# A change to a kernel

A Trainium2 kernel in raw Bass. Each change is traced through the code before it is run; then its result is given, and at the end why.

## The inputs

From the reference program:

~~~python
D_MODEL = 1024
BATCH = 1
SEQ = 1024
DEPTH = 1
HEAD_DIM = 64
GDN_HEADS = 6
GDN_DIM = GDN_HEADS * HEAD_DIM
GDN_CONV = 4
GDN_CHUNK = 64
NSA_HEADS = 6
NSA_KV_HEADS = 2
NSA_GROUP = NSA_HEADS // NSA_KV_HEADS
NSA_DIM = NSA_HEADS * HEAD_DIM
NSA_KV_DIM = NSA_KV_HEADS * HEAD_DIM
CMP_STRIDE = 16
CMP_LEN = 2 * CMP_STRIDE
SEL_BLOCK = 64
SEL_TOPK = 8
WINDOW = 512
Q_BLOCK = 128
CONV_CH = 256
CONV_WIDTH = 31
MIX_DIM = GDN_DIM + NSA_DIM + CONV_CH
D_FF = 2816
FFN_CONV = 3
ROPE_THETA = 10000.0
EPS = 1e-6
NEG = -1e30
FORCE = 1e4
SPLIT_SIZES = (GDN_DIM, GDN_DIM, GDN_DIM, GDN_DIM, GDN_HEADS, GDN_HEADS,
               NSA_DIM, NSA_KV_DIM, NSA_KV_DIM, NSA_KV_DIM, NSA_KV_DIM, NSA_KV_DIM, NSA_KV_DIM,
               3 * NSA_HEADS, 2 * CONV_CH)
IN_DIM = sum(SPLIT_SIZES)
kernel_name = "hybrid_gdn_nsa_conformer_block"
_drawn_inputs = setup_inputs
def setup_inputs(seed: int = 0) -> dict:
    key = jax.random.key(seed)
    ks = jax.random.split(key, 26)
    f32 = jnp.float32
    nrm = lambda k, shape, sc: jax.random.normal(k, shape, f32) * sc
    gain = lambda k, n: 1.0 + 0.05 * jax.random.normal(k, (DEPTH, n), f32)
    dt = jnp.exp(jax.random.uniform(ks[10], (DEPTH, GDN_HEADS), f32, math.log(1e-3), math.log(1e-1)))
    return {
        "x": jax.random.normal(ks[0], (BATCH, SEQ, D_MODEL), f32),
        "positions": (jnp.arange(SEQ, dtype=jnp.int32)[None, :]
                      + jax.random.randint(ks[1], (BATCH, 1), 0, SEQ, dtype=jnp.int32)),
        "norm_mix_pre": gain(ks[2], D_MODEL),
        "norm_mix_post": gain(ks[3], D_MODEL),
        "norm_ffn_pre": gain(ks[4], D_MODEL),
        "norm_ffn_post": gain(ks[5], D_MODEL),
        "w_in": nrm(ks[6], (DEPTH, D_MODEL, IN_DIM), D_MODEL ** -0.5),
        "w_out": nrm(ks[7], (DEPTH, MIX_DIM, D_MODEL), MIX_DIM ** -0.5),
        "gdn_conv_w": nrm(ks[8], (DEPTH, GDN_CONV, 3 * GDN_DIM), GDN_CONV ** -0.5),
        "gdn_a_log": jnp.log(jax.random.uniform(ks[9], (DEPTH, GDN_HEADS), f32, 1.0, 16.0)),
        "gdn_dt_bias": dt + jnp.log(-jnp.expm1(-dt)),
        "gdn_norm_g": gain(ks[11], HEAD_DIM),
        "nsa_cmp_wk": nrm(ks[12], (DEPTH, CMP_LEN, HEAD_DIM, HEAD_DIM), (CMP_LEN * HEAD_DIM) ** -0.5),
        "nsa_cmp_wv": nrm(ks[13], (DEPTH, CMP_LEN, HEAD_DIM, HEAD_DIM), (CMP_LEN * HEAD_DIM) ** -0.5),
        "nsa_cmp_pe_k": nrm(ks[14], (DEPTH, CMP_LEN, HEAD_DIM), 0.02),
        "nsa_cmp_pe_v": nrm(ks[15], (DEPTH, CMP_LEN, HEAD_DIM), 0.02),
        "cc_dw_w": nrm(ks[16], (DEPTH, CONV_WIDTH, CONV_CH), CONV_WIDTH ** -0.5),
        "cc_dw_b": nrm(ks[17], (DEPTH, CONV_CH), 0.02),
        "cc_ln_g": gain(ks[18], CONV_CH),
        "cc_ln_b": nrm(ks[19], (DEPTH, CONV_CH), 0.02),
        "ffn_w_up": nrm(ks[20], (DEPTH, D_MODEL, 2 * D_FF), D_MODEL ** -0.5),
        "ffn_conv_w": nrm(ks[21], (DEPTH, FFN_CONV, 2 * D_FF), FFN_CONV ** -0.5),
        "ffn_w_down": nrm(ks[22], (DEPTH, D_FF, D_MODEL), D_FF ** -0.5),
    }
def setup_inputs(seed=0):
    import zlib
    import numpy as np
    out = dict(_drawn_inputs(seed))
    spreads = {}
    factors = {'nsa_cmp_pe_k': 22.322, 'nsa_cmp_pe_v': 4.584, 'cc_dw_b': 3.027, 'cc_ln_b': 5.28}
    for name, (base, spread) in spreads.items():
        noise = np.random.default_rng([zlib.crc32(name.encode()), seed]).standard_normal(out[name].shape)
        drawn = base * np.exp(spread * noise) if base else spread * noise
        out[name] = __import__('jax').numpy.asarray(drawn.astype(out[name].dtype))
    for name, factor in factors.items():
        out[name] = (out[name] * factor).astype(out[name].dtype)
    return out
~~~

## The kernel

This version passes the check below. Parts that the changes do not touch are left out, as marked.

~~~python
import math
from contextlib import ExitStack
import numpy as np
import concourse.bass as bass
from concourse import mybir
F32 = mybir.dt.float32
BF16 = mybir.dt.bfloat16
I32 = mybir.dt.int32
ACT = mybir.ActivationFunctionType
ALU = mybir.AluOpType
AX = mybir.AxisListType
P = 128
S = 1024
D = 1024
NT = S // P
KD = D // P
HD = 64
GH = 6
GDIM = GH * HD
CH = 64
NH = 6
KV = 2
GRP = NH // KV
STRIDE = 16
CLEN = 32
NCMP = S // STRIDE - 1
# ... lines 27 to 41 left out
CM_BLOCKS = [(C_CU, 512), (C_GQ, 384), (C_GK, 384), (C_GV, 384), (C_NKC, 256)]
TM_BLOCKS = [(C_GZ, GDIM + 2 * GH), (C_NKS, 512), (C_NQ, NH * HD + 3 * NH)]
# ... lines 44 to 47 left out
    def view(self, at, shape, dtype=F32):
        words = int(np.prod(shape)) * (1 if dtype in (F32, I32) else 2) // (1 if dtype in (F32, I32) else 4)
        v = self.arena[:, at:at + words]
        if dtype != F32:
            v = v.bitcast(dtype)
        if len(shape) > 1:
            names = " ".join(f"d{i}" for i in range(len(shape)))
            v = v.rearrange(f"p ({names}) -> p {names}", **{f"d{i}": n for i, n in enumerate(shape)})
        return v
def bc(ap, dim, n):
    v = ap.unsqueeze(dim)
    shape = list(v.shape)
    shape[dim] = n
    return v.broadcast_to(shape)
class Count:
    def __init__(self, sem):
        self.sem, self.n = sem, 0
    def up(self, ins):
        ins.then_inc(self.sem, 1)
        self.n += 1
        return ins
    def settle(self, eng):
        eng.wait_ge(self.sem, self.n)
# ... lines 71 to 76 left out
BLOCKS = CM_BLOCKS + TM_BLOCKS
NCM = len(CM_BLOCKS)
# ... lines 79 to 82 left out
LEVELS = 6
# ... lines 84 to 217 left out
def build(nc, a, out, scratch):
    ctx = ExitStack()
    with ctx:
        sem_names = {}
        def sem(name):
            if name not in sem_names:
                sem_names[name] = ctx.enter_context(nc.semaphore(name))
            return sem_names[name]
# ... lines 226 to 229 left out
        R = Regions(arena)
        psum = ctx.enter_context(nc.psum_tensor("psum", [P, 8, 512], F32))
        hT_hi = R.view(0, [KD, S], BF16)
        hT_lo = R.view(4096, [KD, S], BF16)
        wst = [R.view(8192 + 1024 * c, [2, 512]) for c in range(4)]
        wb_hi = [R.view(12288 + 4096 * s, [KD, 512], BF16) for s in range(2)]
        wb_lo = [R.view(12288 + 4096 * s + 2048, [KD, 512], BF16) for s in range(2)]
# ... lines 237 to 251 left out
        at = [50272]
# ... lines 253 to 295 left out
        Ic = small([CH])
# ... lines 297 to 310 left out
        m1 = [8192]
        def mix1(shape, dtype=F32):
            w = int(np.prod(shape)) // (2 if dtype == BF16 else 1)
            v_ = R.view(m1[0], shape, dtype)
            m1[0] += w
            assert m1[0] <= 20480, m1
            return v_
        m2 = [40032]
        def mix2(shape, dtype=F32):
            w = int(np.prod(shape)) // (2 if dtype == BF16 else 1)
            v_ = R.view(m2[0], shape, dtype)
            m2[0] += w
            assert m2[0] <= 50272, m2
            return v_
        Umask = mix1([CH])
        SL = mix1([P])
        strict = mix1([CH])
        Ucum = mix1([P])
        half_ones = [mix1([P]) for _ in range(2)]
        blk_of = mix1([S], BF16)
        cmask = mix1([NT, CH], BF16)
        nm = mix1([LEVELS, CH])
        assert m1[0] <= 10240
        ctok = R.view(44128, [NT, CCH])
        cact = R.view(46176, [2, S])
# ... lines 336 to 355 stand in the diff
        mtmp = sq2.rearrange("p h d -> p (h d)").rearrange("p (h c) -> p h c", h=3)
        vcbd = mix1([3, P])
        kdec = [mix2([GH, HD]) for _ in range(2)]
# ... lines 359 to 365 stand in the diff
        oacc = mix2([NH, HD])
        otmp = mix2([NH, HD])
        mtmp_n = otmp.rearrange("p h d -> p (h d)").rearrange("p (h c) -> p h c", h=3)
        csc = mix2([NH, CH])
        cmpg = mix2([NSLC, NSLC])
        cmpe = mix2([NSLC, NSLC])
# ... lines 372 to 436 left out
        def conf_act(act):
# ... lines 438 to 445 left out
            act.activation(mix_hi[:, 6:8, :], cact, ACT.Copy).then_inc(sem("cc_hi"), 1)
        nsa_pt = [s for s in MIX if s[0] in ("Nq", "Nc2", "Nidx", "NT", "No")]
        def pt_use(step):
            return nsa_pt.index(step)
        nsa_slot = [s for s in nsa_pt if s[0] in ("Nc2", "NT")]
        def pts(step):
# ... lines 452 to 460 stand in the diff
            sp.dma_start(alog, a["gdn_a_log"][0].partition_broadcast(P)).then_inc(sem("gp_in"), 16)
            sp.wait_ge(sem("wc_zero"), 2)
            for w, dst, name in (("nsa_cmp_wk", wck, "wck_in"), ("nsa_cmp_wv", wcv, "wcv_in")):
                if dst is wcv:
                    sp.wait_ge(sem("wc_zero"), 4)
                for kv in range(KV):
                    r = slice(HD * kv, HD * kv + HD)
                    sp.dma_start(dst[r, :, HD * kv:HD * kv + HD], a[w][0].rearrange("l d e -> d l e")).then_inc(sem(name), 16)
# ... lines 469 to 472 left out
        def mixer_constants(pool, own, part):
# ... lines 474 to 478 left out
            if part == 0:
                pool.wait_ge(sem("w_hi"), 4 * len(BLOCKS))
                pool.wait_ge(sem("w_lo"), 4 * len(BLOCKS))
# ... lines 482 to 539 left out
        def mixer_pool(pool):
# ... lines 541 to 545 left out
            pool.tensor_tensor(mix_lo[:, 6:8, :], cact, mix_hi[:, 6:8, :], ALU.subtract).then_inc(sem("cc_lo"), 1)
# ... lines 547 to 552 left out
            o = kc[0:NCMP].rearrange("p (h e d) -> p h e d", h=2, e=2)
            c_ = vn.rearrange("p h d -> p (h d)")[0:NCMP, 0:P].rearrange("p (h e d) -> p h e d", h=2, e=2)
# ... lines 555 to 562 stand in the diff
                pool.wait_ge(sem("g_n"), 2 * t + 2)
                scaled(kb, kn, beta, t).then_inc(sem("g_kq"), 1)
                scaled(qg, qn, EG, t).then_inc(sem("g_kq"), 1)
                pool.wait_ge(sem("g_kq"), 2 * t + 2)
                scaled(kbg, kb, EG, t).then_inc(sem("g_kk2"), 1)
# ... lines 568 to 570 left out
            def A3a(t):
                if t:
                    pool.wait_ge(sem("g_uwm"), 2 * t)
# ... lines 574 to 587 stand in the diff
            def C2(t):
                pool.wait_ge(sem("c_hi"), t + 1)
                tok = slice(t * P, (t + 1) * P)
                pool.tensor_tensor(mix_lo[:, 0:3, tok], mtmp, mix_hi[:, 0:3, tok], ALU.subtract).then_inc(sem("m_lo"), 1)
            def Nc1(t):
                if t == 0:
                    pool.wait_ge(sem("n_pcn"), 1)
                    pool.affine_select(out=csc, in_=csc, compare_op=ALU.is_ge, fill=0.0, base=-(CLEN - 1),
# ... lines 596 to 599 left out
            def Nc3(t):
                add(t, 0)
            def Ne(t, kind):
                if kind == 0:
                    add(t, 1)
            def No(t):
                pool.wait_ge(sem("n_hi"), t + 1)
                tok = slice(t * P, (t + 1) * P)
                pool.tensor_tensor(mix_lo[:, 3:6, tok], mtmp_n, mix_hi[:, 3:6, tok], ALU.subtract).then_inc(sem("mn_lo"), 1)
# ... lines 609 to 615 stand in the diff
                    steps[step[0]](*step[1:])
        def mixer_act(act):
            flat = lambda x: x.rearrange("p h d -> p (h d)")
# ... lines 619 to 625 left out
            act.activation(stat_c, zab[:, :, GDIM + GH:], ACT.Exp, scale=-1.0).then_inc(sem("gp_e"), 1)
# ... lines 627 to 630 left out
            for c in range(2):
                for par, rows in enumerate((LO, HI)):
                    src = psum[rows, 4, 128 + 64 * c:176 + 64 * c].rearrange("p (t h e) -> p t h e", t=NT, e=2)[:, :, :, par]
                    act.activation(EGL[rows, :, c, :], src, ACT.Exp).then_inc(sem("gp_exp"), 1)
# ... lines 635 to 637 left out
            for p, kv in ((0, 0), (1, 0), (2, 1)):
                act.activation(vcbd[0:NCMP, p, 0:HD], vc[:, HD * kv:HD * kv + HD], ACT.Copy).then_inc(sem("vc_out"), 1)
# ... lines 640 to 650 stand in the diff
                act.wait_ge(sem("g_ss"), t + 1)
                act.activation(rs, ss, ACT.Ln, bias=eps_c).then_inc(sem("g_ln"), 1)
                act.wait_ge(sem("g_ln"), t + 1)
                act.activation(rs, rs, ACT.Exp, scale=-0.5).then_inc(sem("g_rs"), 1)
            def A2a(t):
                act.wait_ge(sem("g_t1"), 2 * t + 2)
# ... lines 657 to 665 stand in the diff
            def X(t, l):
                act.wait_ge(sem("g_Xm"), 4 * t + l)
                act.activation(flat(Xc), psum[:, 1, 0:GDIM], ACT.Copy).then_inc(sem("g_X"), 1)
            def XT(t, l):
                act.wait_ge(sem("g_Tm"), LEVELS * t + l + 1)
                act.activation(flat(Tc), psum[:, 0, 0:GDIM], ACT.Copy).then_inc(sem("g_Tc"), 1)
            def A4(t):
                act.wait_ge(sem("g_uwm"), 2 * t + 1)
                act.activation(flat(uu[t % 2]), psum[:, 0, 0:GDIM], ACT.Copy).then_inc(sem("g_uw"), 1)
                act.wait_ge(sem("g_uwm"), 2 * t + 2)
                act.activation(flat(nwT[t % 2]), psum[:, 1, 0:GDIM], ACT.Copy, scale=-1.0).then_inc(sem("g_uw"), 1)
            def C1(t):
                act.wait_ge(sem("b_o"), t + 1)
                if t:
                    act.wait_ge(sem("m_lo"), t)
                act.activation(flat(sq2), psum[:, 3, 0:GDIM], ACT.Square).then_inc(sem("c_sq"), 1)
# ... lines 682 to 686 left out
            def C2(t):
                act.wait_ge(sem("c_tp"), t + 1)
                tok = slice(t * P, (t + 1) * P)
                act.activation(flat(mtmp), psum[:, 2, 0:GDIM], ACT.Copy, scale=gng).then_inc(sem("c_m"), 1)
                act.wait_ge(sem("c_m"), t + 1)
                act.activation(mix_hi[:, 0:3, tok], mtmp, ACT.Copy).then_inc(sem("c_hi"), 1)
            def Nq(t):
                act.wait_ge(sem("n_ptm"), pt_use(("Nq", t)) + 1)
                ps = psum[:, 6, 0:GDIM].rearrange("p (g c) -> p g c", g=GRP)
                act.activation(qpad[LO, 0], ps[LO], ACT.Copy).then_inc(sem("n_q"), 1)
                act.activation(qpad[HI, 1], ps[HI], ACT.Copy).then_inc(sem("n_pt"), 1)
            def Nc1(t):
# ... lines 699 to 718 left out
                act.activation(pts(("NT", t, kind, h, n))[:, 0:(b1 - b0) * P], psum[:, 6, 0:(b1 - b0) * P], ACT.Copy).then_inc(sem("n_pt"), 1)
            def No(t):
# ... lines 721 to 725 left out
            def WO(c):
                act.wait_ge(*late(f"wo_st{c % 4}", 16 * (c // 4 + 1)))
                act.activation(wo_hi[:, c], wo_st[c % 4], ACT.Copy).then_inc(late("wo_hi")[0], 1)
            run(dict(WO=WO, A1a=A1a, A1s=A1s, A2a=A2a, A2b=A2b, A3a=A3a, X=X, XT=XT, A4=A4, C1=C1, C1s=C1s, C2=C2, Nq=Nq, Nc1=Nc1, Nc2=Nc2,
                     Nidx=Nidx, Ns=Ns, NT=NT_, No=No))
        def mixer_dve(v):
            flat = lambda x: x.rearrange("p h d -> p (h d)")
            own = Count(sem("dve_own2"))
            def then(ins):
                own.up(ins)
                own.settle(v)
# ... lines 737 to 745 left out
            v.scalar_tensor_tensor(out=g3, in0=g3, scalar=-1.0, in1=bc(alog, 1, NT), op0=ALU.mult, op1=ALU.mult).then_inc(sem("graw"), 1)
            then(v.tensor_scalar(stat_c, stat_c, 1.0, None, ALU.add))
            then(v.reciprocal(beta.rearrange("p (t h) -> p t h", h=GH), stat_c))
            then(v.tensor_scalar(gate, gate, 1.0, None, ALU.add))
            then(v.reciprocal(gate, gate))
            v.wait_ge(sem("kc_mm"), 1)
            ps = psum[0:NCMP, 6, 0:P].rearrange("p (c d) -> p c d", d=32)
            for tab, dst in ((cos_t, vn), (sin_t, on)):
# ... lines 754 to 762 stand in the diff
            def A1n(t):
                v.wait_ge(sem("g_rs"), t + 1)
                v.scalar_tensor_tensor(out=qn, in0=psum[:, 0, 0:GDIM].rearrange("p (h d) -> p h d", h=GH), scalar=HD ** -0.5,
                                       in1=bc(rs[:, 0:GH], 2, HD), op0=ALU.mult, op1=ALU.mult).then_inc(sem("g_n"), 1)
                v.tensor_tensor(kn, psum[:, 1, 0:GDIM].rearrange("p (h d) -> p h d", h=GH), bc(rs[:, GH:], 2, HD), ALU.mult)\
                    .then_inc(sem("g_n"), 1)
            def A1b(t):
                v.wait_ge(sem("g_v"), t + 1)
                v.tensor_tensor(vb, psum[:, 0, 0:GDIM].rearrange("p (h d) -> p h d", h=GH),
# ... lines 772 to 808 stand in the diff
                v.wait_ge(sem("b_vm"), n + 1)
                v.tensor_tensor(flat(vn)[rows], psum[rows, 2, 0:GDIM], flat(uu[t % 2])[rows], ALU.add).then_inc(sem("b_vn"), 1)
                v.wait_ge(sem("b_o1"), n + 1)
                then(v.tensor_tensor(Sbd, Sbd, bc(EGL[:, t, c], 2, P), ALU.mult))
            def B2(t, c):
                n = 2 * t + c
                v.wait_ge(sem("b_dm"), n + 1)
                ps = psum[:, 2, 0:GDIM].rearrange("p (h c) -> p h c", h=3)
                for rows in (LO, HI):
                    v.tensor_tensor(Sbd[rows, :, rows], Sbd[rows, :, rows], ps[rows, :, rows], ALU.add).then_inc(sem("b_S"), 1)
            def C1r(t):
                v.wait_ge(sem("c_sq"), t + 1)
                v.tensor_reduce(ss2, sq2, AX.X, ALU.add).then_inc(sem("c_ss"), 1)
            def C1n(t):
                v.wait_ge(sem("c_rs"), t + 1)
                v.tensor_tensor(on, psum[:, 3, 0:GDIM].rearrange("p (h d) -> p h d", h=GH), bc(rs2, 2, HD), ALU.mult).then_inc(sem("c_on"), 1)
            gates = gate.rearrange("p t (h k) -> p t h k", k=3)
            heads = lambda ap: ap.rearrange("p (h d) -> p h d", h=NH)
            def Nc1(t):
                v.wait_ge(sem("n_cm"), t + 1)
                ps = heads(psum[:, 4, 0:GDIM])
# ... lines 830 to 832 left out
                v.tensor_tensor(csc, ps, bc(cmx, 2, CH), ALU.subtract).then_inc(sem("n_csc"), 1)
            def Nc1b(t):
# ... lines 835 to 838 left out
            def Nc3(t):
# ... lines 840 to 873 left out
            def Ne(t, kind):
                v.wait_ge(sem("n_exp"), s_use(t, kind, NH - 1) + 1)
                then(v.reciprocal(coef, psums[:, NH * kind:NH * kind + NH]))
                then(v.tensor_tensor(coef, coef, gates[:, t, :, 1 + kind], ALU.mult))
                v.wait_ge(sem("n_om"), 3 * t + (1 if kind else 3))
                o = heads(psum[:, 7, 0:GDIM])
                if kind:
                    if t:
                        v.wait_ge(sem("n_ptm"), pt_use(("No", t - 1)) + 1)
                    v.tensor_tensor(oacc, o, bc(coef, 2, HD), ALU.mult).then_inc(sem("n_oc"), 1)
# ... lines 884 to 890 stand in the diff
            pe.wait_ge(sem("cc_tok"), NT)
            for cat, w, bank, name, out_ in ((kcat, wck, 6, "wck_in", "kc_mm"), (vcat, wcv, 7, "wcv_in", "vc_mm")):
                pe.wait_ge(sem(name), 32)
                for l in range(CLEN):
                    lhs = cat[:, l // STRIDE, l:l + STRIDE * (NCMP - 1) + 1:STRIDE]
                    ins = pe.matmul(psum[0:NCMP, bank, 0:P], lhs, w[:, l], start=(l == 0), stop=(l == CLEN - 1))
# ... lines 897 to 911 left out
            flat = lambda x: x.rearrange("p h d -> p (h d)")
# ... lines 913 to 920 left out
            def A1b(t):
                pe.wait_ge(sem("g_n"), 2 * t + 2)
                tok = slice(t * P, (t + 1) * P)
# ... lines 924 to 926 left out
            def A2a(t):
                blocks(1, flat(kn), "g_t1")
                pe.wait_ge(sem("g_vb"), t + 1)
                pe.wait_ge(sem("g_kq"), 2 * t + 2)
                blocks(0, flat(kb), "g_t1")
# ... lines 932 to 992 stand in the diff
                rows = (LO, HI)[c]
                pe.wait_ge(sem("g_uw"), 2 * t + 2)
                if n:
# ... lines 996 to 998 left out
                for p in range(3):
                    ins = pe.matmul(psum[rows, 2, p * P:(p + 1) * P], nwT[t % 2][:, p, rows], Sbd[:, p], start=True, stop=True)
# ... lines 1001 to 1003 left out
                for p in range(3):
                    ins = pe.matmul(psum[rows, 3, p * P:(p + 1) * P], qgT[t % 2][:, p, rows], Sbd[:, p], start=(p == 0), stop=True,
                                    skip_group_check=True)
                ins.then_inc(sem("b_o1"), 1)
            def B2(t, c):
                rows = (LO, HI)[c]
                pe.wait_ge(sem("b_vn"), 2 * t + c + 1)
                for p in range(3):
                    ins = pe.matmul(psum[:, 2, p * P:(p + 1) * P], flat(kdec[t % 2])[rows, p * P:(p + 1) * P],
# ... lines 1013 to 1023 stand in the diff
                blocks(2, flat(on), "c_tp")
            def pt_free(step):
# ... lines 1026 to 1033 left out
            def Nc1(t):
# ... lines 1035 to 1059 left out
            def Nc3(t):
# ... lines 1061 to 1072 left out
            def Ns(t, kind, h):
# ... lines 1074 to 1082 left out
                for c0 in range(k0, k1, 4):
                    c1 = min(c0 + 4, k1)
                    bank = 4 + (c0 - k0) // 4
# ... lines 1086 to 1090 left out
                    if sel:
                        ins = pe.matmul(o, selT[0:NSLC, kv], blk_of[0:NSLC, c0 * P:c1 * P], start=False, stop=True,
                                    skip_group_check=True)
# ... lines 1094 to 1098 left out
            def NT_(t, kind, h, n):
# ... lines 1100 to 1103 left out
                k0, _ = key_blocks(t, kind)
# ... lines 1105 to 1108 left out
            def NV(t, kind, h, n):
# ... lines 1110 to 1116 left out
                for b in range(b0, b1):
                    ins = pe.matmul(psum[:, 7, h * HD:(h + 1) * HD], pts(("NT", t, kind, h, n))[:, (b - b0) * P:(b - b0 + 1) * P],
                                    vsw[:, b, kind, kv * HD:kv * HD + HD], start=(h == 0 and b == k0), stop=True,
                                    skip_group_check=True)
                if h == NH - 1 and b1 == k1:
                    ins.then_inc(sem("n_om"), 1)
            def No(t):
# ... lines 1124 to 1128 left out
            run(dict(A1a=A1a, A1b=A1b, A2a=A2a, A2b=A2b, A3a=A3a, A3b=A3b, M=M, X=X, XT=XT, A4=A4, B1=B1, B2=B2, B3=B3,
                     C2=C2, Nq=Nq, Nc1=Nc1, Nc2=Nc2, Nc3=Nc3, Nidx=Nidx, Ns=Ns, NT=NT_, NV=NV, No=No))
# ... lines 1131 to 1308 left out
        def up_dve(v):
            taps = pcol[:, PC_FCONV:PC_FCONV + 6 * NF].rearrange("p (l j) -> p l j", j=NF)
            def body(i, first):
                for s in range(2):
# ... lines 1313 to 1318 left out
                    for g in range(2):
                        ps = up_ps[s][:, g]
# ... lines 1321 to 1423 left out
        def down_pe(pe):
# ... lines 1425 to 1441 left out
            for m in range(2):
# ... lines 1443 to 1445 left out
                    for s in range(2):
                        step(2 * i + s, s, m, "")
                if m == 0:
# ... lines 1449 to 1454 stand in the diff
        def silu(act, c):
            act.wait_ge(sem("conv_done"), c + 1)
            act.activation(qkvT[:, c], qkvT[:, c], ACT.Silu).then_inc(sem("qkv_ready"), 1)
        def kt_copy(act, t):
            act.wait_ge(sem("kT_done"), t + 1)
            act.activation(kT2[:, :, t * P:(t + 1) * P],
                           tp_ps[t % 2][:, 0:256].rearrange("p (w c) -> p w c", w=2), ACT.Copy).then_inc(sem("kT_out"), 1)
        def h_gain(v, t):
# ... lines 1463 to 1465 left out
            ps = cm_ps[t % 2].rearrange("p (k c) -> p k c", k=KD)
            v.tensor_tensor(x_hg[t % 2], ps, bc(pcol[:, PC_GMIX:PC_GMIX + KD], 2, P), ALU.mult).then_inc(sem("h_gained"), 1)
# ... lines 1468 to 1477 left out
        def _(sp):
# ... lines 1479 to 1491 left out
            for half in range(2):
                c = slice(HD * half, HD * half + HD)
                sp.dma_start(prow[PC_GNG:PC_GNG + 1, 0, c], a["gdn_norm_g"]).then_inc(sem("prow_in"), 16)
                sp.dma_start(prow[4:4 + CLEN, 2, c], a["nsa_cmp_pe_k"][0]).then_inc(sem("prow_in"), 16)
                sp.dma_start(prow[36:36 + CLEN, 2, c], a["nsa_cmp_pe_v"][0]).then_inc(sem("prow_in"), 16)
# ... lines 1497 to 1499 left out
            sp.dma_start(pos_i[0:NCMP, NT:NT + 1],
                         a["positions"][0, CLEN - 1:S].rearrange("(n o) -> n o", o=1)[0:(NCMP - 1) * STRIDE + 1:STRIDE, :],
# ... lines 1502 to 1513 stand in the diff
                        sp.dma_start(wst[c][:, :, 0:384], wv[c][:, :, col:col + 384]).then_inc(sem(f"w_st{c}"), 16)
                        sp.dma_start(wst[c][:, :, 384:402], wv[c][:, :, C_NG:C_NG + 18]).then_inc(sem("w_gate"), 16)
                    elif (col, n) == TM_BLOCKS[1]:
                        sp.dma_start(wst[c][:, :, 0:n], wv[c][:, :, col:col + n]).then_inc(sem(f"w_st{c}"), 16)
                    else:
                        sp.dma_start(wst[c][:, :, 0:n], wv[c][:, :, col:col + n]).then_inc(sem(f"w_st{c}"), 16)
# ... lines 1520 to 1524 left out
        def _(pool):
            own = Count(sem("pool_own"))
            own_consts = Count(sem("pool_own2"))
            pool.memset(prow, 0.0).then_inc(sem("prow_zeroed"), 1)
            pool.memset(pos_i, 0).then_inc(sem("pos_zeroed"), 1)
            own.up(pool.memset(eps_c, EPS))
            own.up(pool.memset(ident, 0.0))
            own.up(pool.memset(identb, 0.0))
            own.settle(pool)
# ... lines 1534 to 1536 left out
            for t in range(NT):
                pool.wait_ge(sem("h_hi"), t + 1)
# ... lines 1539 to 1550 stand in the diff
                    for t in range(NT):
                        s = t % 2
# ... lines 1553 to 1558 left out
                        pool.tensor_tensor(o[:, :, :, 0, :], vc[:, :, :, 0, :], vs[:, :, :, 1, :], ALU.subtract).then_inc(sem("rot"), 1)
# ... lines 1560 to 1562 left out
                if b == NCM + 2:
                    for t in range(NT):
# ... lines 1565 to 1574 left out
                        pool.tensor_tensor(o[:, :, :, 0, :], vc[:, :, :, 0, :], vs[:, :, :, 1, :], ALU.subtract).then_inc(sem("rot"), 1)
# ... lines 1576 to 1583 left out
        def _(act):
            act.wait_ge(sem("pool_own"), 3)
            for t in range(NT):
                act.wait_ge(sem(f"x_in{t % 4}"), 16 * (t // 4 + 1))
                act.activation(psum[:, 4:6, :].rearrange("p a b -> p (a b)"), x_in[t % 4], ACT.Square,
# ... lines 1589 to 1610 stand in the diff
            act.wait_ge(sem("rope_arg"), 2)
            act.activation(cos_t, turns, ACT.Sin).then_inc(sem("rope_tab"), 1)
            i = 0
            for b in range(NCM):
                for _, j in [x for x in CM_ORDER if x[0] == b]:
                    ps = cm_ps[i % 2]
                    act.wait_ge(sem("cm_done"), i + 1)
                    if b == 0:
                        if j < 2:
                            act.activation(cacc[:, j], ps, ACT.Copy).then_inc(sem("cu_out"), 1)
                        else:
                            act.wait_ge(sem("pcol_ready"), 3)
                            act.wait_ge(sem("rope_tab"), 2)
                            act.activation(glu[:, j - 2], ps, ACT.Tanh, scale=0.5).then_inc(sem("cu_out"), 1)
# ... lines 1625 to 1635 left out
            for b in range(3):
                for t in range(NT):
                    n = b * NT + t
                    act.wait_ge(sem("tm_done"), n + 1)
                    ps = tm_ps[n % 2]
# ... lines 1641 to 1659 left out
        def _(v):
# ... lines 1661 to 1684 left out
            for t in range(NT):
                v.wait_ge(sem("rms"), t + 1)
                own.up(v.reciprocal(rstd[:, t:t + 1], rms[:, t:t + 1]))
                own.settle(v)
# ... lines 1689 to 1691 left out
                if t == 0:
                    v.wait_ge(sem("pcol_tp"), 3)
                    for j in range(3):
                        v.tensor_copy(pcol[:, j * P:(j + 1) * P], psum[:, 6, j * P:(j + 1) * P]).then_inc(sem("pcol_ready"), 1)
                    v.wait_ge(sem("pcol_ready"), 3)
# ... lines 1697 to 1703 stand in the diff
            def cc_taps(c, s0, s1):
                for s in range(s0, s1):
                    col = PC_CCW + 2 * (CW - 1 - s) + c
                    w = pcol[:, col:col + 1]
                    if s == 0:
                        own.up(v.tensor_scalar(cacc[:, c], glu[:, c], w, pcol[:, PC_CCB + c:PC_CCB + c + 1], ALU.mult, ALU.add))
                    else:
                        own.settle(v)
# ... lines 1712 to 1714 left out
            for b in range(NCM):
                for _, j in [x for x in CM_ORDER if x[0] == b]:
                    ps = cm_ps[i % 2]
# ... lines 1718 to 1734 left out
                    elif b == 4:
                        v.wait_ge(sem("cm_done"), i + 1)
                        dst = (kcat, vcat)[j]
# ... lines 1738 to 1750 left out
            for b in (1, 2):
                for t in range(NT):
                    n = b * NT + t
                    ps = tm_ps[n % 2]
# ... lines 1755 to 1781 left out
        def _(pe):
# ... lines 1783 to 1803 left out
            for b in range(NCM):
                pe.wait_ge(sem("w_lo"), 4 * b + 4)
                for _, j in [x for x in CM_ORDER if x[0] == b]:
# ... lines 1807 to 1816 left out
                    ps = cm_ps[i % 2]
# ... lines 1818 to 1825 left out
            for b in range(3):
                B = NCM + b
                n_cols = BLOCKS[B][1]
                pe.wait_ge(sem("w_lo"), 4 * B + 4)
                for t in range(NT):
# ... lines 1831 to 1837 left out
                    ps = tm_ps[n % 2][:, 0:n_cols]
# ... lines 1839 to 1874 left out
~~~

## The check

Each version is built for the chip and then run in the instruction-level simulator with its race detector on. The run must end, and the outputs must be finite and agree with the reference within bounds. A version can fail by a data race, a semaphore race, a deadlock, NaN or inf, wrong values, a read of memory that it has not written, or a refusal by the build. The simulator fills memory that was never written with NaN and refuses most reads of bytes that still belong to an earlier tile.

## Change 1, to the kernel above

~~~diff
--- before.py
+++ after.py
@@ -336,20 +336,17 @@
         mix_hi = R.view(0, [KD, S], BF16)
         mix_lo = R.view(4096, [KD, S], BF16)
         qn, kn, kb, kbg, qg, vb = [mix1([GH, HD]) for _ in range(6)]
-        MIbd = mix1([GH, P])
         kTn = mix1([3, P])
-        kbTp = mix1([3, 2, P])
-        qTp = mix1([3, 2, P])
+        kbT = mix1([3, P])
+        qT = mix1([3, P])
         Drhs = mix1([GH, CH])
         DTc = mix1([GH, CH])
         DTs = mix1([GH, CH])
         LTc = mix1([GH, CH])
-        sq = R.view(m1[0] - GH * CH, [2 * GH, HD])
-        QTc = mix1([GH, CH])
-        LTbd = mix1([GH, P])
-        Tbd = mix1([GH, P])
+        sq = mix1([2 * GH, HD])
         Xc, Tc, MIc = Drhs, qg, kb
         Sbd = mix1([3, P])
+        m1[0] = 14336 + CLEN * P
         vn = mix1([GH, HD])
         on = mix1([GH, HD])
         sq2 = mix1([GH, HD])
@@ -359,7 +356,7 @@
         qgT = [mix2([3, P]) for _ in range(2)]
         uu = [mix2([GH, HD]) for _ in range(2)]
         nwT = [mix2([3, P]) for _ in range(2)]
-        QTbd = [mix2([GH, P]) for _ in range(2)]
+        QTc = [mix2([GH, CH]) for _ in range(2)]
         qpad = mix2([KV, GRP, P])
         Pb = [mix2([S]) for _ in range(2)]
         PTs = [mix2([512]) for _ in range(2)]
@@ -452,9 +449,6 @@
             return PTs[nsa_slot.index(step) % 2]
         def s_use(t, kind, h):
             return 2 * NH * t + NH * (1 - kind) + h
-        def bd(dst, src, rows):
-            c = slice(rows.start, rows.stop)
-            return dst[rows, :, c], src[rows]
         LO, HI = slice(0, CH), slice(CH, P)
         def mixer_loads(sp):
             sp.dma_start(dtb, a["gdn_dt_bias"][0].partition_broadcast(P)).then_inc(sem("gp_in"), 16)
@@ -555,8 +549,7 @@
             s_ = on.rearrange("p h d -> p (h d)")[0:NCMP, 0:P].rearrange("p (h e d) -> p h e d", h=2, e=2)
             pool.tensor_tensor(o[:, :, 0, :], c_[:, :, 0, :], s_[:, :, 1, :], ALU.subtract).then_inc(sem("kc_rot"), 1)
             pool.tensor_tensor(o[:, :, 1, :], s_[:, :, 0, :], c_[:, :, 1, :], ALU.add).then_inc(sem("kc_rot"), 1)
-            for m in (qpad, qTp, QTbd[0], QTbd[1]):
-                pool.memset(m, 0.0).then_inc(sem("mix_zero"), 1)
+            pool.memset(qpad, 0.0).then_inc(sem("mix_zero"), 1)
             def scaled(dst, src, by, t):
                 return pool.tensor_tensor(dst, src, bc(by[:, GH * t:GH * t + GH], 2, HD), ALU.mult)
             def A1b(t):
@@ -574,14 +567,6 @@
                 pool.tensor_tensor(Drhs, bc(Umask, 1, GH), bc(graw[:, GH * t:GH * t + GH], 2, CH), ALU.mult).then_inc(sem("g_drhs"), 1)
                 pool.wait_ge(sem("g_DT"), t + 1)
                 pool.tensor_tensor(DTs, DTc, bc(strict, 1, GH), ALU.mult).then_inc(sem("g_DTs"), 1)
-            def A3b(t):
-                pool.wait_ge(sem("g_QTc"), t + 1)
-                if t >= 2:
-                    pool.wait_ge(sem("b_o"), t - 1)
-                for rows in (LO, HI):
-                    d_, s_ = bd(QTbd[t % 2], QTc, rows)
-                    pool.tensor_copy(d_, s_).then_inc(sem("g_QT"), 1)
-                pool.wait_ge(sem("g_QT"), 2 * t + 2)
             def C1(t):
                 pool.wait_ge(sem("c_on"), t + 1)
                 pool.tensor_tensor(on, on, zab[:, t, 0:GDIM].rearrange("p (h d) -> p h d", h=GH), ALU.mult).then_inc(sem("c_og"), 1)
@@ -609,7 +594,7 @@
             def WO(c):
                 pool.wait_ge(*late("wo_hi", c + 1))
                 pool.tensor_tensor(wo_lo[:, c], wo_st[c % 4], wo_hi[:, c], ALU.subtract).then_inc(late("wo_lo")[0], 1)
-            run(dict(WO=WO, A1b=A1b, A3a=A3a, A3b=A3b, C1n=C1, C2=C2, Nc1b=Nc1, Nc3=Nc3, Ne=Ne, No=No))
+            run(dict(WO=WO, A1b=A1b, A3a=A3a, C1n=C1, C2=C2, Nc1b=Nc1, Nc3=Nc3, Ne=Ne, No=No))
         def run(steps):
             for step in MIX:
                 if step[0] in steps:
@@ -640,11 +625,9 @@
             act.activation(flat(qn)[0:NCMP, P:2 * P], vc, ACT.Copy).then_inc(sem("vc_out"), 1)
             act.wait_ge(sem("kcT_mm"), 1)
             act.activation(kcT, psum[:, 2, 0:CH], ACT.Copy).then_inc(sem("kcT_out"), 1)
-            act.wait_ge(sem("mix_zero"), 4)
+            act.wait_ge(sem("mix_zero"), 1)
             def A1a(t):
                 act.wait_ge(sem("g_qk"), t + 1)
-                if t:
-                    act.wait_ge(sem("g_QT"), 2 * t)
                 for i in range(2):
                     act.activation(flat(sq)[:, GDIM * i:GDIM * i + GDIM], psum[:, i, 0:GDIM], ACT.Square).then_inc(sem("g_sq"), 1)
             def A1s(t):
@@ -657,9 +640,7 @@
                 act.activation(kTn, psum[:, 1, 0:GDIM].rearrange("p (h c) -> p h c", h=3), ACT.Copy).then_inc(sem("g_kT"), 1)
             def A2b(t):
                 act.wait_ge(sem("g_t2"), 2 * t + 2)
-                ps = psum[:, 1, 0:GDIM].rearrange("p (h c) -> p h c", h=3)
-                for par, rows in enumerate((LO, HI)):
-                    act.activation(qTp[rows, :, par, :], ps[rows], ACT.Copy).then_inc(sem("g_qT"), 1)
+                act.activation(flat(qT), psum[:, 1, 0:GDIM], ACT.Copy).then_inc(sem("g_qT"), 1)
             def A3a(t):
                 act.wait_ge(sem("g_D"), t + 1)
                 act.activation(flat(DTc), psum[:, 0, 0:GDIM], ACT.Exp).then_inc(sem("g_DT"), 1)
@@ -754,9 +735,7 @@
                 v.tensor_tensor(flat(dst)[0:NCMP, 0:P].rearrange("p (c d) -> p c d", d=32), ps, bc(tab[0:NCMP, NT], 1, 4), ALU.mult)\
                     .then_inc(sem("kc_mul"), 1)
             v.wait_ge(sem("vc_mm"), 1)
-            for m in (kbTp, LTbd, MIbd, Tbd, Sbd):
-                own.up(v.memset(m, 0.0))
-            own.settle(v)
+            then(v.memset(Sbd, 0.0))
             def A1r(t):
                 v.wait_ge(sem("g_sq"), 2 * t + 2)
                 v.tensor_reduce(ss, sq, AX.X, ALU.add).then_inc(sem("g_ss"), 1)
@@ -772,37 +751,23 @@
                                 bc(beta[:, GH * t:GH * t + GH], 2, HD), ALU.mult).then_inc(sem("g_vb"), 1)
             def A2a(t):
                 v.wait_ge(sem("g_t1"), 2 * t + 2)
-                ps = psum[:, 0, 0:GDIM].rearrange("p (h c) -> p h c", h=3)
-                for par, rows in enumerate((LO, HI)):
-                    v.tensor_copy(kbTp[rows, :, par, :], ps[rows]).then_inc(sem("g_kbT"), 1)
+                v.tensor_copy(flat(kbT), psum[:, 0, 0:GDIM]).then_inc(sem("g_kbT"), 1)
             def A2b(t):
                 v.wait_ge(sem("g_t2"), 2 * t + 2)
                 v.tensor_copy(flat(qgT[t % 2]), psum[:, 0, 0:GDIM]).then_inc(sem("g_qgT"), 1)
             def A3a(t):
                 v.wait_ge(sem("g_DTs"), t + 1)
                 v.wait_ge(sem("g_kk"), t + 1)
-                then(v.tensor_tensor(flat(LTc), psum[:, 1, 0:GDIM], flat(DTs), ALU.mult))
-                for rows in (LO, HI):
-                    d_, s_ = bd(LTbd, LTc, rows)
-                    v.tensor_copy(d_, s_).then_inc(sem("g_LT"), 1)
+                v.tensor_tensor(flat(LTc), psum[:, 1, 0:GDIM], flat(DTs), ALU.mult).then_inc(sem("g_LT"), 1)
             def A3b(t):
                 v.wait_ge(sem("g_qk2"), t + 1)
-                if t:
-                    v.wait_ge(sem("g_QT"), 2 * t)
-                v.tensor_tensor(flat(QTc), psum[:, 0, 0:GDIM], flat(DTc), ALU.mult).then_inc(sem("g_QTc"), 1)
+                if t >= 2:
+                    v.wait_ge(sem("b_o"), t - 1)
+                v.tensor_tensor(flat(QTc[t % 2]), psum[:, 0, 0:GDIM], flat(DTc), ALU.mult).then_inc(sem("g_QTc"), 1)
             def M(t, l):
                 v.wait_ge(sem("g_M"), LEVELS * t + l + 1)
                 v.tensor_tensor(MIc, psum[:, 0, 0:GDIM].rearrange("p (h c) -> p h c", h=GH), bc(nm[:, l], 1, GH), ALU.mult)\
                     .then_inc(sem("g_MIc"), 1)
-                v.wait_ge(sem("g_MIc"), LEVELS * t + l + 1)
-                for rows in (LO, HI):
-                    d_, s_ = bd(MIbd, MIc, rows)
-                    v.tensor_copy(d_, s_).then_inc(sem("g_MI"), 1)
-            def XT(t, l):
-                v.wait_ge(sem("g_Tc"), LEVELS * t + l + 1)
-                for rows in (LO, HI):
-                    d_, s_ = bd(Tbd, Tc.rearrange("p h d -> p (h d)").rearrange("p (h c) -> p h c", h=GH), rows)
-                    v.tensor_copy(d_, s_).then_inc(sem("g_Tbd"), 1)
             def B1(t, c):
                 rows = (LO, HI)[c]
                 n = 2 * t + c
@@ -884,7 +849,7 @@
                 else:
                     v.wait_ge(sem("n_acc"), 2 * t + 1)
                     v.tensor_tensor(otmp, o, bc(coef, 2, HD), ALU.mult).then_inc(sem("n_ot"), 1)
-            run(dict(A1r=A1r, A1n=A1n, A1b=A1b, A2a=A2a, A2b=A2b, A3a=A3a, A3b=A3b, M=M, XT=XT, B1=B1, B2=B2, C1r=C1r,
+            run(dict(A1r=A1r, A1n=A1n, A1b=A1b, A2a=A2a, A2b=A2b, A3a=A3a, A3b=A3b, M=M, B1=B1, B2=B2, C1r=C1r,
                      C1n=C1n, Nc1=Nc1, Nc1b=Nc1b, Nc3=Nc3, Nr=Nr, Ns=Ns, Ne=Ne))
         def mixer_pe(pe):
             pe.wait_ge(sem("rot_mul"), 2 * NT)
@@ -932,61 +897,63 @@
             def A2b(t):
                 pe.wait_ge(sem("g_kT"), t + 1)
                 blocks(1, flat(qn), "g_t2")
-                pe.wait_ge(sem("g_kbT"), 2 * t + 2)
+                pe.wait_ge(sem("g_kbT"), t + 1)
                 blocks(0, flat(qg), "g_t2")
             def products(bank, rhs, s):
-                for c, rows in enumerate((LO, HI)):
-                    for p in range(3):
-                        ins = pe.matmul(psum[rows, bank, p * P:(p + 1) * P].rearrange("p (e i) -> p e i", e=2),
-                                        kTn[:, p, rows], rhs[:, p, :, rows], start=True, stop=True)
+                for p in range(3):
+                    for c0 in range(2):
+                        for e, par in enumerate((LO, HI)):
+                            rows = (LO, HI)[c0 ^ e]
+                            h = 2 * p + e
+                            ins = pe.matmul(psum[rows, bank, h * CH:(h + 1) * CH], kTn[par, p, rows], rhs[par, p, rows],
+                                            start=True, stop=True)
                 ins.then_inc(sem(s), 1)
+            def per_chunk(out, lhs, rhs, start=True):
+                for h in range(GH):
+                    for rows in (LO, HI):
+                        ins = pe.matmul(out[rows, h * CH:(h + 1) * CH], lhs[rows, h], rhs[rows, h], start=start, stop=True,
+                                        skip_group_check=True)
+                return ins
             def A3a(t):
                 pe.wait_ge(sem("g_qgT"), t + 1)
                 pe.wait_ge(sem("g_drhs"), t + 1)
                 o = psum[:, 0, 0:GDIM].rearrange("p (h c) -> p h c", h=GH)
                 pe.matmul(o, identb, bc(maskD, 1, GH), start=True, stop=True, skip_group_check=True)
                 pe.matmul(o, SL, Drhs, start=False, stop=True, skip_group_check=True).then_inc(sem("g_D"), 1)
-                pe.wait_ge(sem("g_qT"), 2 * t + 2)
-                products(1, kbTp, "g_kk")
+                pe.wait_ge(sem("g_qT"), t + 1)
+                products(1, kbT, "g_kk")
             def A3b(t):
                 pe.wait_ge(sem("g_DT"), t + 1)
-                products(0, qTp, "g_qk2")
+                products(0, qT, "g_qk2")
             def M(t, l):
                 if l == 0:
                     pe.wait_ge(sem("g_QTc"), t + 1)
-                    pe.wait_ge(sem("g_LT"), 2 * t + 2)
+                    pe.wait_ge(sem("g_LT"), t + 1)
                 else:
                     pe.wait_ge(sem("g_Tc"), LEVELS * t + l)
                     if l >= 2:
                         pe.wait_ge(sem("g_X"), 4 * t + l - 1)
                 o = psum[:, 0, 0:GDIM].rearrange("p (h c) -> p h c", h=GH)
                 pe.matmul(o, identb, bc(negI, 1, GH), start=True, stop=True, skip_group_check=True)
-                x = [Ic] * GH if l == 0 else [(MIc if l == 1 else Xc)[:, h] for h in range(GH)]
-                for h in range(GH):
-                    ins = pe.matmul(o[:, h], LTbd[:, h], x[h], start=False, stop=True, skip_group_check=True)
-                ins.then_inc(sem("g_M"), 1)
+                x = bc(Ic, 1, GH) if l == 0 else MIc if l == 1 else Xc
+                per_chunk(psum[:, 0, :], LTc, x, start=False).then_inc(sem("g_M"), 1)
             def X(t, l):
                 pe.wait_ge(sem("g_MIc"), LEVELS * t + l + 1)
-                pe.wait_ge(sem("g_Tbd"), 2 * (LEVELS * t + l))
-                for h in range(GH):
-                    ins = pe.matmul(psum[:, 1, h * CH:(h + 1) * CH], Tbd[:, h], MIc[:, h], start=True, stop=True)
-                ins.then_inc(sem("g_Xm"), 1)
+                pe.wait_ge(sem("g_Tc"), LEVELS * t + l)
+                per_chunk(psum[:, 1, :], Tc, MIc).then_inc(sem("g_Xm"), 1)
             def XT(t, l):
-                pe.wait_ge(sem("g_MI"), 2 * (LEVELS * t + l + 1))
-                tc_ = Tc.rearrange("p h d -> p (h d)")
-                for h in range(GH):
-                    r = Ic if l == 0 else tc_[:, h * CH:(h + 1) * CH]
-                    ins = pe.matmul(psum[:, 0, h * CH:(h + 1) * CH], MIbd[:, h], r, start=True, stop=True)
-                ins.then_inc(sem("g_Tm"), 1)
+                pe.wait_ge(sem("g_MIc"), LEVELS * t + l + 1)
+                per_chunk(psum[:, 0, :], MIc, bc(Ic, 1, GH) if l == 0 else Tc).then_inc(sem("g_Tm"), 1)
             def A4(t):
-                pe.wait_ge(sem("g_Tbd"), 2 * LEVELS * (t + 1))
+                pe.wait_ge(sem("g_Tc"), LEVELS * (t + 1))
                 pe.wait_ge(sem("g_kk2"), 2 * t + 2)
-                for h in range(GH):
-                    ins = pe.matmul(psum[:, 0, h * HD:(h + 1) * HD], Tbd[:, h], vb[:, h], start=True, stop=True)
-                ins.then_inc(sem("g_uwm"), 1)
-                for h in range(GH):
-                    rows = (LO, HI)[h % 2]
-                    ins = pe.matmul(psum[rows, 1, (h // 2) * P:(h // 2 + 1) * P], kbg[:, h], Tbd[:, h], start=True, stop=True)
+                per_chunk(psum[:, 0, :], Tc, vb).then_inc(sem("g_uwm"), 1)
+                for p in range(3):
+                    for c0 in range(2):
+                        for e, par in enumerate((LO, HI)):
+                            rows = (LO, HI)[c0 ^ e]
+                            ins = pe.matmul(psum[par, 1, p * P + rows.start:p * P + rows.stop], kbg[rows, 2 * p + e],
+                                            Tc[rows, 2 * p + e], start=True, stop=True)
                 ins.then_inc(sem("g_uwm"), 1)
             def B1(t, c):
                 n = 2 * t + c
@@ -1013,11 +980,8 @@
                                     flat(vn)[rows, p * P:(p + 1) * P], start=True, stop=True)
                 ins.then_inc(sem("b_dm"), 1)
             def B3(t):
-                pe.wait_ge(sem("g_QT"), 2 * t + 2)
-                for h in range(GH):
-                    ins = pe.matmul(psum[:, 3, h * HD:(h + 1) * HD], QTbd[t % 2][:, h], vn[:, h], start=False, stop=True,
-                                    skip_group_check=True)
-                ins.then_inc(sem("b_o"), 1)
+                pe.wait_ge(sem("g_QTc"), t + 1)
+                per_chunk(psum[:, 3, :], QTc[t % 2], vn, start=False).then_inc(sem("b_o"), 1)
             def C2(t):
                 pe.wait_ge(sem("c_og"), t + 1)
                 pe.wait_ge(sem("b_S"), 4 * t + 4)
@@ -1449,6 +1413,17 @@
                     pe.wait_ge(*late("a_lo", NF))
                 step(NF - 2, 0, m, "")
                 step(NF - 1, 1, m, "last")
+        def split_hi_part(act, b, c):
+            n = BLOCKS[b][1]
+            act.wait_ge(sem(f"w_st{c}"), 16 * (b + 1))
+            if b == NCM + 2:
+                act.wait_ge(sem("w_gate"), 64)
+            act.activation(wb_hi[b % 2][:, 2 * c:2 * c + 2, 0:n], wst[c][:, :, 0:n], ACT.Copy).then_inc(sem("w_hi"), 1)
+        def split_lo_part(eng, b, c):
+            n = BLOCKS[b][1]
+            eng.wait_ge(sem("w_hi"), 4 * b + c + 1)
+            eng.tensor_tensor(wb_lo[b % 2][:, 2 * c:2 * c + 2, 0:n], wst[c][:, :, 0:n],
+                              wb_hi[b % 2][:, 2 * c:2 * c + 2, 0:n], ALU.subtract).then_inc(sem("w_lo"), 1)
         def h_hi(act, t):
             act.wait_ge(sem("h_gained"), t + 1)
             act.activation(hT_hi[:, :, t * P:(t + 1) * P], x_hg[t % 2], ACT.Copy).then_inc(sem("h_hi"), 1)
@@ -1502,12 +1477,14 @@
                          allow_slow_non_contiguous=True
                          ).then_inc(sem("pos_in"), 16)
             sp.dma_start(inv_t, a["inv"][0].partition_broadcast(P)).then_inc(sem("pos_in"), 16)
-            for t in range(4, NT):
+            def x_load(t):
                 sp.wait_ge(sem("h_scaled"), t - 3)
                 sp.dma_start(x_in[t % 4], x_d[0, t * P:(t + 1) * P, :]).then_inc(sem(f"x_in{t % 4}"), 16)
             wv = w_in[0].rearrange("(c k p) n -> c p k n", k=2, p=P)
             for b, (col, n) in enumerate(BLOCKS):
                 for c in range(4):
+                    if b == 0:
+                        x_load(4 + c)
                     if b:
                         sp.wait_ge(sem("w_lo"), 4 * (b - 1) + c + 1)
                     if (col, n) == TM_BLOCKS[2]:
@@ -1539,12 +1516,9 @@
                 pool.tensor_tensor(hT_lo[:, :, t * P:(t + 1) * P], x_hg[t % 2], hT_hi[:, :, t * P:(t + 1) * P],
                                    ALU.subtract).then_inc(sem("h_lo"), 1)
             def split_lo(b):
-                n = BLOCKS[b][1]
                 for c in range(4):
-                    pool.wait_ge(sem("w_hi"), 4 * b + c + 1)
-                    pool.tensor_tensor(wb_lo[b % 2][:, 2 * c:2 * c + 2, 0:n], wst[c][:, :, 0:n],
-                                       wb_hi[b % 2][:, 2 * c:2 * c + 2, 0:n], ALU.subtract).then_inc(sem("w_lo"), 1)
-            split_lo(0)
+                    split_lo_part(pool, b, c)
+            pool.wait_ge(sem("w_lo"), 4)
             split_lo(1)
             for b in range(len(BLOCKS)):
                 if b == NCM + 1:
@@ -1589,22 +1563,20 @@
                                accum_out=ssq[:, t:t + 1]).then_inc(sem("ssq"), 1)
                 act.wait_ge(sem("ssq"), t + 1)
                 act.activation(rms[:, t:t + 1], ssq[:, t:t + 1], ACT.Sqrt, bias=eps_c, scale=1.0 / D).then_inc(sem("rms"), 1)
-                if t >= 1:
-                    h_hi(act, t - 1)
+                if t >= 2:
+                    h_hi(act, t - 2)
+                if t >= 4:
+                    split_hi_part(act, 0, t - 4)
+            h_hi(act, NT - 2)
             h_hi(act, NT - 1)
             def split_hi(b):
-                n = BLOCKS[b][1]
                 if b >= 2:
                     if b - 2 < NCM:
                         act.wait_ge(sem("cm_done"), CM_AFTER[b - 2])
                     else:
                         act.wait_ge(sem("tm_done"), NT * (b - 1 - NCM))
                 for c in range(4):
-                    act.wait_ge(sem(f"w_st{c}"), 16 * (b + 1))
-                    if b == NCM + 2:
-                        act.wait_ge(sem("w_gate"), 64)
-                    act.activation(wb_hi[b % 2][:, 2 * c:2 * c + 2, 0:n], wst[c][:, :, 0:n], ACT.Copy).then_inc(sem("w_hi"), 1)
-            split_hi(0)
+                    split_hi_part(act, b, c)
             split_hi(1)
             act.wait_ge(sem("rope_arg"), 1)
             act.activation(sin_t, ang, ACT.Sin).then_inc(sem("rope_tab"), 1)
@@ -1697,7 +1669,10 @@
                     own.up(v.tensor_scalar(pcol[:, PC_CCW:PC_CCW + 62], pcol[:, PC_CCW:PC_CCW + 62], 0.5, None, ALU.mult))
                 if t >= 1:
                     h_gain(v, t - 1)
+                if t >= 5:
+                    split_lo_part(v, 0, t - 5)
             h_gain(v, NT - 1)
+            split_lo_part(v, 0, 3)
             rope_tables()
             i = 0
             conv_at = [0]
~~~

### Trace

1. Hunks in order.
- Allocation: `MIbd`, `LTbd`, `Tbd` go; `kbT`, `qT` become [3,P]; `sq` gets its own words; `m1[0] = 14336 + CLEN * P` follows `Sbd`.
- `QTbd` becomes `QTc[2]` in mix2; `bd` goes.
- Pool zeroes only `qpad` (`mix_zero` 1); Pool `A3b` and `g_QT` go.
- ACT: `mix_zero` wait 1, no `g_QT` wait, one `qT` copy from bank 1.
- DVE: only `Sbd` zeroed; one increment each of `g_kbT`, `g_LT`; `A3b` writes `QTc[t % 2]`; `g_MI`, `g_Tbd` go.
- PE: `products` (banks 0, 1), `per_chunk` (banks 0, 1, 3) and `A4` become 64x64 matmuls alternating LO and HI.
- `split_hi_part`, `split_lo_part`; SP interleaves `x_load` with block 0 of `wst`; DVE does block 0 of `wb_lo`; Pool waits `w_lo` 4; ACT delays `h_hi` to t-2.

2. mix1 space in words. The start is at most 10240. Six [6,64] tiles take 2304; `kTn`, `kbT`, `qT` 1152; four [6,64] tiles 1536; `sq` 768; `Sbd` 384. The sum is 6144, so the end is at most 16384, below the jump to 14336+4096 = 18432. After it `vn`, `on`, `sq2`, `vcbd` add 1536, giving 19968 against 20480: 2048 bytes spare. Further `mix1` calls may stand in lines 372 to 436, which are left out. The old use was at most 10240+9600+1536 = 21376 by the same bound, above 20480, so the true start is at most 9344 and the new `Sbd` ends at most at 15488.

3. Does the new layout clobber a compression weight? The constant suggests a CLEN*P region at 14336 to 18432, but the placement of `wck`/`wcv` is left out. With a start near 9248 (64+128+64+128+256+512+256+384 = 1792 from 8192 gives 9984). That 9984 disagrees with the bound 9344, so the old total is recounted: 2304, `MIbd` 768, `kTn` 384, `kbTp`+`qTp` 1536, four tiles 1536, `QTc` 384, `LTbd`+`Tbd` 1536, `Sbd` 384 = 8832, not 9600. Then 9984+8832+1536 = 20352, which fits. Corrected: the new tiles span 9984 to 16128; `sq` covers 14976 to 15744, `Sbd` 15744 to 16128. `v.memset(Sbd)` follows `v.wait_ge(sem("vc_mm"), 1)`, after both compression matmul chains, so a weight there is already consumed.

4. Counts at t=0, 3, 7. `g_kbT`, `g_qT`, `g_LT` rise once per tile and are waited at 1, 4, 8. `g_Tc` rises 6 per tile: PE `X(t,l)` waits 6t+l, the copy of level l-1; `A4` waits 6, 24, 48. `XT` waits `g_MIc` 6t+l+1. `mix_zero` has one increment and one wait. All are reachable.

5. Removed waits. `QTc[t % 2]` overwrite: `b_o >= t-1` means `B3(t-2)` has read it; t=2 waits 1, t=7 waits 6. `sq` no longer aliases `LTc`/`QTc`, so the dropped `g_QT` wait in ACT `A1a` guards nothing; the DVE read of `sq` in tile t-1 precedes `g_ss`, which ACT `A1s` waits on. `MIc` overwrite at level l+1: `g_M` comes from a matmul issued after `XT(l)` and `X(l)`, and the Trainium skill (TensorE: Matmul & The Clock Gate) states that matmuls complete in program order. `Tc` is `qg`: Pool rewrites it in `A1b(t+1)` after `g_n`, which chains back to PE `g_qk`, assumed issued after `A4(t)`; the `MIX` order is left out. ACT `XT(l)` writes `Tc` after `g_Tm`, which follows the PE reads.

6. Values. `products`: `kTn[par, p, rows]` holds head 2p+e on partitions `par`, tokens `rows` in columns; the output goes to partitions `rows`, columns of head h. That is the old zero-padded product. `A4` second half: output partitions `par`, columns p*128+rows, from `kbg[rows, h]` and `Tc[rows, h]`, matching the old block-diagonal result. In `M`, the start=True `identb` matmul sets the bits over 384 columns on all quadrants, so the start=False chunks add. In `B3`, `B1` wrote bank 3 per half, so the chunks add there too.

7. Front end ordering. SP `x_load(4)` waits `h_scaled` 1, then loads `wst[0]`; ACT at t=4 waits `x_in0` 32, then `w_st0` 16. `wst[3]` needs `h_scaled` 4, from DVE tile 3, which needs `rms` 4. DVE `h_gain(t-1)` reusing `x_hg[(t-1) % 2]` may wait on `h_lo` of t-3 (lines left out); ACT issues `h_hi(t-3)` at trip t-1, earlier than `rms` t+1. DVE at t=5 waits `w_hi` 1, given at ACT trip 4; the last waits 4, given at trip 7. No cycle appears.

8. `w_lo` now has two incrementing engines. Could a wait be met by either? DVE gives 1 to 4; Pool waits `w_lo` 4 before its own increments, so 5 onward come later. SP waits 1 to 4 for block 1 are met by DVE alone. Whether `x_in` or `x_hg` overlap `wst` or `wb_hi[0]` (12288 onward), now written during the tile loop, rests on lines 237 to 251, left out.

9. Row tiles in one bank. In `per_chunk`, consecutive matmuls read operands at partition 0 and at 64, so they are different row tiles, and write `out[LO]` and `out[HI]` of one bank with no wait between them. The Trainium skill (PSUM — Partial Sum Buffer) quotes that different row tiles cannot access one bank at the same time, and measures the collision per bank and quadrant. Adjacent pairs in `per_chunk` go to quadrants 0-1 and 2-3, and each quadrant is always written by the same row tile, so by the measured rule they are apart.

10. `products` and `A4` differ. For p=0 `products` issues (par, rows): (LO,LO), (HI,HI), (LO,HI), (HI,LO), then for p=1 (LO,LO). The second and third matmuls come from row tiles 64 and 0 and both write partitions 64-127 of the same bank, at columns 64-127 and 0-63. The fourth and the fifth come from row tiles 64 and 0 and both write partitions 0-63. These neighbours occupy disjoint array tiles, can overlap in time, and have no semaphore between them; disjoint columns do not help, since the guard is by bank and quadrant. In `A4` the operand rows run LO, HI, HI, LO and the outputs LO, HI, LO, HI: neighbours differ in quadrant, but the first and third share partitions 0-63 of bank 1 from row tiles 0 and 64, also unguarded. The old `products` and `A4` contracted over all 128 partitions, so this pattern is new. The first instance is `products(1, kbT, "g_kk")` in `A3a(0)`.

11. Weighing. Space, counts, values and the front-end waits close on printed lines, with overlaps in left-out allocations untested. The fault that follows from printed lines is step 10: unordered TensorE writes from different row tiles into one bank and quadrant, issued on every schedule from tile 0. Whether the tool reports it as a conflict at run time or the build refuses it is not stated; the forecast is a PSUM bank conflict in bank 1 at the first `products` call.

Verdict before the run: it fails with a data race (chance of passing: 42 in 100).

### Result

The version failed with a data race.

~~~text
PsumBankConflict: PSUM bank conflict (core 0): PE WRITE(psum) and the earlier PE WRITE(psum) both use PSUM bank 1, partitions 64-95, and nothing orders them: the earlier instruction is PE instruction #1550 and engine PE is only synchronized with PE instructions through #1546. PSUM collision: two Tensor Engine matmuls from different row tiles (stationary operands at SBUF partitions 64 and 0, tiling mode 64x64) write the same PSUM bank quadrant (partitions 64-127 and 64-127) without ordering. The PE array runs different row tiles of one tiling mode concurrently; on trn2 this is NRT error 1004 (PSUM_COLLISION) at 4 or more fp32 columns per matmul and silently wrong sums at 1-2 columns.
Prior Instruction I-6014 :  PE Matmult out=[dt.float32@psum_set+262720:[[4096, 64], [1, 64]]] in=[dt.float32@arena_set+3417536:[[53200, 64], [1, 64]], dt.float32@arena_set+3417152:[[53200, 64], [1, 64]]] start_tensor_calc=True stop_tensor_calc=True tile_size=(64, 64) tile_position=(64, 64) 
Current Instruction I-6015 :  PE Matmult out=[dt.float32@psum_set+262656:[[4096, 64], [1, 64]]] in=[dt.float32@arena_set+12736:[[53200, 64], [1, 64]], dt.float32@arena_set+12352:[[53200, 64], [1, 64]]] start_tensor_calc=True stop_tensor_calc=True tile_size=(64, 64) tile_position=(0, 64) 
~~~

## Trying a fix

Step 10 found this fault. PE instructions I-6014 and I-6015 are the second and third matmuls of `products(1, kbT, "g_kk")`: row tiles 64 and 0, bank 1, both on partitions 64-127, with no wait between them. The second half of `A4` repeats the slip. A repair must group each row tile and wait at the turn.

~~~diff
--- before.py
+++ after.py
@@ -900,10 +900,13 @@
                 pe.wait_ge(sem("g_kbT"), t + 1)
                 blocks(0, flat(qg), "g_t2")
+            row_turn = Count(sem("pe_row_turn"))
             def products(bank, rhs, s):
-                for p in range(3):
-                    for c0 in range(2):
-                        for e, par in enumerate((LO, HI)):
-                            rows = (LO, HI)[c0 ^ e]
-                            h = 2 * p + e
+                for e, par in enumerate((LO, HI)):
+                    if e:
+                        row_turn.up(ins)
+                        row_turn.settle(pe)
+                    for p in range(3):
+                        h = 2 * p + e
+                        for rows in (LO, HI):
                             ins = pe.matmul(psum[rows, bank, h * CH:(h + 1) * CH], kTn[par, p, rows], rhs[par, p, rows],
                                             start=True, stop=True)
@@ -949,8 +952,10 @@
                 pe.wait_ge(sem("g_kk2"), 2 * t + 2)
                 per_chunk(psum[:, 0, :], Tc, vb).then_inc(sem("g_uwm"), 1)
-                for p in range(3):
-                    for c0 in range(2):
+                for c, rows in enumerate((LO, HI)):
+                    if c:
+                        row_turn.up(ins)
+                        row_turn.settle(pe)
+                    for p in range(3):
                         for e, par in enumerate((LO, HI)):
-                            rows = (LO, HI)[c0 ^ e]
                             ins = pe.matmul(psum[par, 1, p * P + rows.start:p * P + rows.stop], kbg[rows, 2 * p + e],
                                             Tc[rows, 2 * p + e], start=True, stop=True)
~~~

All six matmuls of row tile 0 now come first, and PE waits for the last of them before row tile 64 writes the bank. `per_chunk` keeps one row tile per quadrant. The new semaphore rises three times per tile, 24 in all, each rise issued before its wait, so no deadlock. What remains is a fault after the first `products` call, such as `Tc` and `MIc` rewritten by Pool for the next tile, which rests on the order in `MIX`. Chance of passing: 84 in 100.

The patched version passed the check.

The run confirms the repair in `products` on the simulator, not on a chip; the like hunk in `A4` was not tested alone. It cures the fault with one completion wait per call, and gives up the overlap of row tiles 0 and 64 there. "A repair must group each row tile" is too strong: a pass may mix them while each output half has one, if a wait precedes the swap.

## Why change 1 failed

The Trainium skill (PSUM — Partial Sum Buffer) gives the rule: unordered TensorE writes from different row tiles of one tiling mode into one bank and quadrant collide, with error 1004 at 4 or more fp32 columns. These write 64, so a chip would be harmed too. The earlier `products` contracted over all 128 partitions, in one row tile.

The AWS guide quoted there bars two row tiles from a whole bank, wider than the quadrant. `per_chunk` still shares a bank across halves.

The trace in hindsight. The forecast was right, and step 10 decided it. Step 2 is false in "10240+9600+1536" (the old total is 8832), "true start is at most 9344" (9984) and "`Sbd` ends at most at 15488" (16128); step 3 is false in "start near 9248" and then corrects all of these. The operand offsets in the message confirm 9984. Steps 2, 3, 5, 7 and 8 rested on left-out lines, so step 11 overstates when it says that space and the front-end waits "close on printed lines"; those changes stand in the patched version, as does `per_chunk` of step 9, which clears them for the simulator only. The second fault that step 10 named, in `A4`, is absent from the patched version; its own failure was not run. The conflict was reported in the run, not by the build.

To carry over. When 128-partition matmuls are split into smaller tiles, list each matmul's operand start partition beside its output bank and partitions. Writes from two different row tiles of one tiling mode into one bank and quadrant must be ordered by a wait on completion, direct or through a chain of waits, or by an explicit drain, even at disjoint columns.
